# A change to a kernel

A Trainium2 kernel in raw Bass. Each change is traced through the code before it is run; then its result is given, and at the end why.

## The inputs

From the reference program:

~~~python
D_MODEL = 1024
BATCH = 1
SEQ = 1024
DEPTH = 1
CHUNK = 64
POOL_WIDTH = 1024
POOL_WINDOWS = (2, 4, 8, 16)
POOL_GROUPS = len(POOL_WINDOWS)
POOL_GROUP_WIDTH = POOL_WIDTH // POOL_GROUPS
HGRN_WIDTH = 1024
HGRN_EXPAND = 128
HGRN_HEADS = HGRN_WIDTH // HGRN_EXPAND
HGRN_HEAD_V = HGRN_WIDTH // HGRN_HEADS
MIX_WIDTH = POOL_WIDTH + HGRN_WIDTH
IN_WIDTH = 2 * POOL_WIDTH + 4 * HGRN_WIDTH
EPS = 1e-6
MIX_WIDTH_2 = D_MODEL
HEAD_DIM = 64
ATTN_WIDTH = MIX_WIDTH_2 // 2
ATTN_HEADS = ATTN_WIDTH // HEAD_DIM
SGU_WIDTH = MIX_WIDTH_2 - ATTN_WIDTH
SGU_GROUP_DIM = 64
SGU_GROUPS = SGU_WIDTH // SGU_GROUP_DIM
SGU_CHUNK = 128
DILATED_PATTERNS = ((128, 1), (512, 4), (2048, 16))
BLOCK_Q = 128
ROPE_THETA = 500000.0
ROT_DIM = HEAD_DIM // 4
ROT_HALF = ROT_DIM // 2
D_FF = ((8 * D_MODEL // 3 + 255) // 256) * 256
IN_PROJ_WIDTH = 3 * ATTN_WIDTH + 2 * SGU_WIDTH
RMS_EPS = 1e-6
LN_EPS = 1e-5
_drawn_inputs = setup_inputs
def setup_inputs(seed=0):
    out = dict(first_inputs(seed))
    for name, value in second_inputs(seed + 1).items():
        if name != "x":
            out[name + "_2"] = value
    return out
def setup_inputs(seed=0):
    import zlib
    import numpy as np
    out = dict(_drawn_inputs(seed))
    spreads = {}
    factors = {'ada_b': 3.178,
     'pool_scale': 12.975,
     'hgrn_norm_w': 10.055,
     'sgu_ln_gain_2': 6.401,
     'sgu_ln_bias_2': 35.819}
    for name, (base, spread) in spreads.items():
        noise = np.random.default_rng([zlib.crc32(name.encode()), seed]).standard_normal(out[name].shape)
        drawn = base * np.exp(spread * noise) if base else spread * noise
        out[name] = __import__('jax').numpy.asarray(drawn.astype(out[name].dtype))
    for name, factor in factors.items():
        out[name] = (out[name] * factor).astype(out[name].dtype)
    return out
~~~

## The kernel

This version passes the check below. Parts that the changes do not touch are left out, as marked.

~~~python
import math
from contextlib import ExitStack
import numpy as np
import concourse.bass as bass
import concourse.mybir as mybir
F32 = mybir.dt.float32
F32R = mybir.dt.float32r
I32 = mybir.dt.int32
ACT = mybir.ActivationFunctionType
ALU = mybir.AluOpType
AX = mybir.AxisListType
P = 128
D = 1024
S = 1024
KT = D // P
NT = S // P
HALF = 512
PAGE = 1024
HEADS = 8
SPANS = [64, 32, 16, 8, 4, 2, 1]
NL = len(SPANS)
POOL_WINDOWS = (2, 4, 8, 16)
GROUPS = 4
G_ORDER = [0, 2, 3, 1]
F_MIN = 1e-19
DH = 64
# ... lines 27 to 31 left out
FT = D_FF // P
EPS = 1e-6
LN_EPS = 1e-5
TWO_PI = 2 * math.pi
TWO_PI_HI = 6.28125
TWO_PI_LO = TWO_PI - TWO_PI_HI
# ... lines 38 to 44 stand in the diff
for _name, _n in VEC:
    VROW[_name] = VROWS
    VROWS += _n
U_HGRN = 0
U_POOL = U_HGRN + 4 * HEADS
U_OUT = U_POOL + 4 * GROUPS
U_IN2 = U_OUT + 16
# ... lines 52 to 55 left out
RAW = 4
TASKS = 13
SPAN_TASK = [4, 5, 6, 8, 9, 10, 11]
SPAN_SLOT = [3, 2, 3, 3, 2, 3, 2]
TASK_U, TASK_O, TASK_MS = 7, 12, 13
C_U, C_G, C_Q, C_F, C_V, C_GH = 0, 8, 16, 24, 32, 40
IN2_BLOCKS = [0, 4, 1, 2, 3]
B_IQ, B_IK, B_IV, B_IU, B_IVS = [IN2_BLOCKS.index(_b) for _b in range(5)]
N_SGU, N_SGU_SQ, N_SGU_NORM = 8, 17, 28
T_ORDER = [4, 5, 6, 7, 0, 1, 2, 3]
# ... lines 66 to 73 stand in the diff
    with ctx:
        def sb(name, shape, dt=F32):
            return ctx.enter_context(nc.sbuf_tensor(name, shape, dt))
        def sem(name):
            return ctx.enter_context(nc.semaphore(name))
        h_hi = sb("h_hi", [P, KT, S], F32R)
        h_lo = sb("h_lo", [P, KT, S], F32R)
        w_raw = sb("w_raw", [P, RAW, 1024])
        w_hi = sb("w_hi", [P, 2, 1024], F32R)
        w_lo = sb("w_lo", [P, 2, 1024], F32R)
        arena = sb("arena", [P, 27 * PAGE])
        ident = sb("ident", [P, P])
        ones = sb("ones", [P, P])
        cols = sb("cols", [P, VROWS])
        lvl_mask = sb("lvl_mask", [P, NL, 64], I32)
        st = sb("st", [P, 160])
        psum = ctx.enter_context(nc.psum_tensor("psum", [P, 8, HALF], F32))
        def page(i, n=1):
            return arena[:, i * PAGE:(i + n) * PAGE]
        def tiles(i, n=NT):
            return page(i, n).rearrange("p (t c) -> p t c", c=PAGE)
        def two_banks(slot):
            return psum[:, 2 * slot:2 * slot + 2, :].rearrange("p b n -> p (b n)")
        def half_bank(n, half):
            return 0 if n == 1 and half == 0 else 4
# ... lines 99 to 104 stand in the diff
        one_lb = st[:, 40:48]
        lb_tmp = st[:, 48:56]
        ss = st[:, 56:72]
        ms = st[:, 72:80]
        rstd = st[:, 80:88]
        end_decay = st[:, 88:96]
# ... lines 111 to 113 left out
        pos = st[:, 120:128]
        sums = st[:, 128:136]
        ms_half0 = st[:, 136:144]
        ms_pair = [st[:, 144 + 4 * i:148 + 4 * i] for i in range(2)]
        rstd_pair = [st[:, 152 + 4 * i:156 + 4 * i] for i in range(2)]
        den_ = page(26)[:, 0:AH * NT]
# ... lines 120 to 127 stand in the diff
        B_SIG, B_K, B_B, B_Q, B_QE, B_VT, B_V, B_KDT, B_KD, B_ATT = range(16, 26)
        B_SQ = 7
        B_S, B_D, B_KL = 2, (3, 4, 7), 5
        U_PAGES = [(16, 21), (17, 18)]
        S_A, S_B = 22, 24
        PW = [23, 19]
        RC = 20
        IDM = ident
        gate_row = page(GATE_ROW)
        mixp = [page(MIX + i) for i in range(16)]
        mix_ring = mixp[8:] + mixp[:8]
        Y = tiles(16)
        XR = tiles(0)
# ... lines 141 to 149 left out
        att_o = q_b
        POST_ROW = page(24)
        ROW_F = page(26)
        actp = [page(i) for i in range(FT)]
        y_half0 = page(22, 4).rearrange("p (t c) -> p t c", c=HALF)
        y_half1 = page(8, 4).rearrange("p (t c) -> p t c", c=HALF)
# ... lines 156 to 170 stand in the diff
                                                    sem("lf_done"), sem("b_done"))
        eb_done, end_done, dk_done, ek_done, kdec_done, qe_done = (
            sem("eb_done"), sem("end_done"), sem("dk_done"), sem("ek_done"), sem("kdec_done"), sem("qe_done"))
        d_done, e_done, kl_done, lvl_done, task_full = (sem("d_done"), sem("e_done"), sem("kl_done"),
                                                        sem("lvl_done"), sem("task_full"))
        v_done, kd_done, diag_done, pick_done, s_done = (sem("v_done"), sem("kd_done"), sem("diag_done"),
                                                         sem("pick_done"), sem("s_done"))
        sq_done, ln_done, rs_done, o1_done, o_done = (sem("sq_done"), sem("ln_done"), sem("rs_done"),
                                                      sem("o1_done"), sem("o_done"))
        pu_done, pgs_done, pg_done, win_step, pd_done, pm_full, pmix_done, pw_in, rc_in = (
            sem("pu_done"), sem("pgs_done"), sem("pg_done"), sem("win_step"), sem("pd_done"), sem("pm_full"),
            sem("pmix_done"), sem("pw_in"), sem("rc_in"))
        sp_hi, sp_lo, yb_full, ycp_done, ysq_done = (sem("sp_hi"), sem("sp_lo"), sem("yb_full"),
                                                     sem("ycp_done"), sem("ysq_done"))
        sum_done, res_step, res_done, spilled = sem("sum_done"), sem("res_step"), sem("res_done"), [sem("spilled0"), sem("spilled1")]
        in2_free, in2_full, lnrow_in, spat_in, bias_in, freq_in = (
            sem("in2_free"), sem("in2_full"), sem("lnrow_in"), sem("spat_in"), sem("bias_in"), sem("freq_in"))
        gelu_done, mean_done, var_done, lnorm = sem("gelu_done"), sem("mean_done"), sem("var_done"), sem("lnorm")
        tril_done, spat_full, spat_tr, sgu_full, sgu_done = (sem("tril_done"), sem("spat_full"), sem("spat_tr"),
                                                             sem("sgu_full"), sem("sgu_done"))
        rope_step, trig_done, rope_done = sem("rope_step"), sem("trig_done"), sem("rope_done")
        s_full, s_moved, max_done, p_done, pt_full, pt_done, pv_full, den_done, ao_done = (
            sem("s_full"), sem("s_moved"), sem("max_done"), sem("p_done"), sem("pt_full"), sem("pt_done"),
            sem("pv_full"), sem("den_done"), sem("ao_done"))
        gate_silu, act_done, out_sent, mixn_done = sem("gate_silu"), sem("act_done"), sem("out_sent"), sem("mixn_done")
        ln2_done = sem("ln2_done")
        block = ctx.enter_context(nc.Block())
        fm = lambda w: w[0].rearrange("(k p) (f c) -> f p k c", p=P, c=P)
        tm = lambda w: w[0].rearrange("(j k p) (n c) -> n j p k c", k=2, p=P, c=HALF)
        w_in_fm, gate_fm, up_fm = fm(ap["w_in"]), fm(ap["w_gate_2"]), fm(ap["w_up_2"])
# ... lines 201 to 206 stand in the diff
                src = src[0] if len(src.shape) > 2 else src
                if name == "sgu_b_spatial_2":
                    flat = src
# ... lines 210 to 226 stand in the diff
                return w_raw[:, s, :].rearrange("p (k c) -> p k c", c=HALF)
            def load(s, dst, src):
# ... lines 229 to 234 stand in the diff
                    load(s, slot_fm(s), w_in_fm[h + c])
            for i, g in enumerate(G_ORDER):
                for s in range(4):
# ... lines 238 to 247 stand in the diff
            for b, blk in enumerate(IN2_BLOCKS):
                for s in range(4):
                    sp.wait_ge(w_ready, U_IN2 + 4 * b + s - 3)
                    load(s, slot_tm(s), w_in2_tm[blk][s])
            for n in range(2):
                for s in range(4):
                    sp.wait_ge(w_ready, U_OUT2 + 4 * n + s - 3)
                    load(s, slot_tm(s), w_out2_tm[n][s])
            for t in range(NT):
                sp.wait_ge(tr_full, T_BASE[4])
                sp.wait_ge(spilled[0], 16 * NT)
                sp.dma_start(XR[:, t, :], x_mid[0][t]).then_inc(x_in[t], 16)
            with sp.Fori(0, FT // 2) as i:
                for s in range(4):
                    sp.wait_ge(w_ready, 4 * i + (U_GU + s - 3))
                    load(s, slot_fm(s), (gate_fm, up_fm)[s % 2][2 * i + s // 2])
            for j in range(FT):
                s = j % RAW
                sp.wait_ge(w_ready, U_DOWN + j - 3)
                load(s, slot_tm(s), down_tm[j // 11][j % 11])
            for t in range(NT):
                sp.wait_ge(sp_lo, 32 + FT + t + 1)
                sp.wait_ge(spilled[1], 16 * NT)
                sp.dma_start(XR[:, t, :], x_mid[1][t]).then_inc(x_in[t], 16)
            for a, t in enumerate(T_ORDER):
                sp.wait_ge(res_done, 2 * NT + a + 1)
                sp.dma_start(ap["out"][t], XR[:, t, :]).then_inc(out_sent, 16)
            sp.wait_ge(out_sent, 16 * NT)
# ... lines 276 to 297 left out
        def _(pe):
            def fm_half(c, out, half):
                o = out[:, half * HALF:(half + 1) * HALF]
                for k in range(KT):
                    wh = w_hi[:, c, k * P:(k + 1) * P]
                    wl = w_lo[:, c, k * P:(k + 1) * P]
                    xh = h_hi[:, k, half * HALF:(half + 1) * HALF]
                    xl = h_lo[:, k, half * HALF:(half + 1) * HALF]
                    pe.matmul(o, wh, xh, start=(k == 0), stop=False)
                    pe.matmul(o, wh, xl, start=False, stop=False)
                    mm = pe.matmul(o, wl, xh, start=False, stop=(k == KT - 1))
                return mm
            def fm_unit(c, out):
                fm_half(c, out, 0)
                return fm_half(c, out, 1)
            def tm_rows(c, kk, k, t, start, stop):
                xh = h_hi[:, k, t * P:(t + 1) * P]
                xl = h_lo[:, k, t * P:(t + 1) * P]
                wh = w_hi[:, c, kk * HALF:(kk + 1) * HALF]
                wl = w_lo[:, c, kk * HALF:(kk + 1) * HALF]
                pe.matmul(psum[:, t, :], xh, wh, start=start, stop=False)
                pe.matmul(psum[:, t, :], xh, wl, start=False, stop=False)
                return pe.matmul(psum[:, t, :], xl, wh, start=False, stop=stop)
            def transposes(n, src, order=range(KT), ready=None):
                for a, k in enumerate(order):
                    if ready is not None and ready[a]:
                        pe.wait_ge(*ready[a])
                    if a >= 2:
                        pe.wait_ge(hi_done, T_BASE[n] + a - 1)
                        pe.wait_ge(lo_done, T_BASE[n] + a - 1)
                    for t in range(NT):
                        o = two_banks(2 + a % 2)[:, t * P:(t + 1) * P]
                        mm = pe.transpose(o, src(t, k), ident[:])
                    mm.then_inc(tr_full, 1)
# ... lines 332 to 368 stand in the diff
                fm_unit(j % 2, out).then_inc(w_used, 1)
            def blocks128(x, i):
                return x[:, i * P:(i + 1) * P]
            def task_t0(h):
                pe.wait_ge(vt_done, h + 1)
                if not (type(h) is int and h == 0):
                    pe.wait_ge(ln_done, h)
                for i in range(NT):
                    mm = pe.transpose(blocks128(two_banks(2), i), blocks128(page(B_VT), i), ident[:])
                mm.then_inc(task_full, 1)
            def task_t1(h):
                pe.wait_ge(kdec_done, h + 1)
                if not (type(h) is int and h == 0):
                    pe.wait_ge(o1_done, h)
                for i in range(NT):
                    mm = pe.transpose(blocks128(two_banks(3), i), blocks128(page(B_KDT), i), ident[:])
                mm.then_inc(task_full, 1)
            def task_diag(h):
# ... lines 387 to 391 left out
                mm.then_inc(task_full, 1)
            def task_span(h, j):
                taken = [(kd_done, h + 1), (diag_done, h + 1), (pick_done, NL * h + 1), (pick_done, NL * h + 3),
                         (s_done, (NT - 1) * h + NT - 1), (pick_done, NL * h + 4), (pick_done, NL * h + 5)][j]
                pe.wait_ge(*taken)
# ... lines 397 to 400 left out
                mm.then_inc(task_full, 1)
# ... lines 402 to 407 left out
            def task_o(h):
# ... lines 409 to 415 left out
                mm.then_inc(task_full, 1)
            def task_ms(h):
# ... lines 418 to 420 left out
                mm.then_inc(task_full, 1)
            def head(h, z):
# ... lines 423 to 438 left out
                task_u(h)
                z(2, 1)
                task_span(h, 3)
                z(3, 0)
                task_span(h, 4)
# ... lines 444 to 453 stand in the diff
                    pe.wait_ge((vt_done, q_done, sig_done, g_done)[j], it + j // 2)
                    pe.wait_ge(w_ready, 4 * it + (j + 1))
                mm = fm_half(j % 2, two_banks(j % 2), half)
                if half:
                    mm.then_inc(w_used, 1)
            head(0, lambda j, half: z_half(1, j, half))
            with pe.Fori(2, HEADS) as it:
                head(it - 1, lambda j, half: z_half(it, j, half))
# ... lines 462 to 485 left out
            def pool_half(j, half):
                if half == 0:
                    pool_slot(0, j)
                    pe.wait_ge(w_ready, U_POOL + j + 1)
# ... lines 490 to 659 left out
            pe.wait_ge(xn_done, 2 * NT + 4)
# ... lines 661 to 665 left out
            pe.wait_ge(xn_done, 3 * NT)
# ... lines 667 to 669 left out
            transpose_half(4, 0, range(4, KT))
            taken(T_END)
            fm_half(0, two_banks(0), 0).then_inc(w_used, 1)
            fm_half(1, two_banks(1), 0).then_inc(w_used, 1)
            def gu_unit(i, j, first):
                if not first:
                    pe.wait_ge(gate_silu if j % 2 == 0 else act_done, 2 * i + (j // 2 - 1))
                pe.wait_ge(w_ready, 4 * i + (U_GU + j + 1))
                fm_unit(j % 2, two_banks(j)).then_inc(w_used, 1)
            for j in (2, 3):
                gu_unit(0, j, True)
            with pe.Fori(1, FT // 2) as i:
                for j in range(4):
                    gu_unit(i, j, False)
            pe.wait_ge(act_done, FT)
            stage_ring(2, U_DOWN, 32, 11)
        @block.scalar
        def _(act):
            A = act.activation
            def copy(out, in_):
# ... lines 690 to 699 stand in the diff
                        act.wait_ge(ss_done, n + t)
                    A(junk, src(t), ACT.Square, accum_out=ss[:, t:t + 1]).then_inc(ss_done, 1)
            def root(m):
                act.wait_ge(ms_done, m + 1)
                A(ms, ms, ACT.Sqrt).then_inc(sqrt_done, 1)
            def take_hi(n, mul=None, add=None, order=range(KT)):
                for a, k in enumerate(order):
                    act.wait_ge(tr_full, T_BASE[n] + a + 1)
                    src = two_banks(2 + a % 2)
                    if mul is None:
                        copy(h_hi[:, k, :], src).then_inc(hi_done, 1)
                    else:
                        A(h_hi[:, k, :], src, ACT.Identity, scale=mul(k), bias=add(k) if add else 0.0).then_inc(hi_done, 1)
            def take_hi_half(n, half, mul):
                for k in range(KT):
# ... lines 715 to 729 stand in the diff
                A(page(B_D[j % 3]), page(B_D[j % 3]), ACT.Exp).then_inc(e_done, 1)
            def front(it, z0):
                act.wait_ge(w_used, z0 + 1)
                if not (type(it) is int and it == 0):
                    act.wait_ge(fc_done, it)
                A(page(B_SIG), two_banks(0), ACT.Sigmoid).then_inc(sig_done, 1)
            def gate_sig(it):
                act.wait_ge(w_used, 4 * it + 2)
                A(mix_slot(it), two_banks(1), ACT.Sigmoid).then_inc(gsig_done, 1)
            def log_f(it):
                act.wait_ge(fc_done, it + 1)
                A(bB, bB, ACT.Ln).then_inc(lf_done, 1)
            def decays(it):
                act.wait_ge(b_done, it + 1)
                A(end_decay, bB.rearrange("p (c t) -> p c t", t=P)[:, :, P - 1], ACT.Exp).then_inc(end_done, 1)
                act.wait_ge(dk_done, it + 1)
                A(page(B_KDT), page(B_KDT), ACT.Exp).then_inc(ek_done, 1)
            def take_q(it, z0):
                act.wait_ge(w_used, z0 + 4)
                if not (type(it) is int and it == 0):
                    act.wait_ge(lvl_done, NL * it)
                copy(page(B_Q), two_banks(1)).then_inc(q_done, 1)
            def take_v(it, z0):
                act.wait_ge(w_used, z0 + 3)
                copy(vt, two_banks(0)).then_inc(vt_done, 1)
            def begin(h):
# ... lines 756 to 760 left out
                A(qe, bB, ACT.Exp).then_inc(eb_done, 1)
            def take_vk(h):
                act.wait_ge(task_full, TASKS * h + 1)
# ... lines 764 to 841 left out
            def y_square(e, n, i, t, u_last):
# ... lines 843 to 848 left out
                A((page(24)[:, 0:HALF], JUNK3, h_hi[:, 7, 0:HALF])[e], psum[:, t, :], ACT.Square,
                  accum_out=ss[:, 8 * n + t:8 * n + t + 1]).then_inc(ysq_done, 1)
# ... lines 851 to 920 left out
            for n in range(N + 2):
                if n >= 2:
                    pt_copy(n - 2)
                if n < N:
                    w = (n // AH + 1) * P
                    act.wait_ge(max_done, n + 1)
                    A(probs[n % 4][:, 0:w], probs[n % 4][:, 0:w], ACT.Exp, bias=neg_max[:, n % 8:n % 8 + 1],
                      accum_out=den_[:, n:n + 1]).then_inc(p_done, 1)
# ... lines 929 to 957 left out
            for r in range(4):
# ... lines 959 to 961 left out
                A(ms_pair[r % 2][:, 0:2], ms_pair[r % 2][:, 0:2], ACT.Sqrt).then_inc(sqrt_done, 1)
        @block.vector
        def _(dve):
            TT, TS, STT = dve.tensor_tensor, dve.tensor_scalar, dve.scalar_tensor_tensor
            def mean_square(src, width, eps):
                TS(ms, src, 1.0 / width, eps, ALU.mult, ALU.add).then_inc(ms_done, 1)
            def invert(m):
                dve.wait_ge(sqrt_done, m + 1)
                dve.reciprocal(rstd, ms).then_inc(rstd_done, 1)
                dve.wait_ge(rstd_done, m + 1)
            def stats(m, src, width, eps):
                mean_square(src, width, eps)
                invert(m)
            def take_lo(n, mul=None, add=None, order=range(KT)):
                for a, k in enumerate(order):
                    dve.wait_ge(hi_done, T_BASE[n] + a + 1)
                    src = two_banks(2 + a % 2)
                    hi = h_hi[:, k, :].bitcast(F32)
                    if mul is None:
                        TT(h_lo[:, k, :], src, hi, ALU.subtract).then_inc(lo_done, 1)
                    elif add is None:
                        STT(h_lo[:, k, :], src, mul(k), hi, ALU.mult, ALU.subtract).then_inc(lo_done, 1)
                    else:
                        if k:
                            dve.wait_ge(lo_done, T_BASE[n] + k)
                        TS(page(JUNK0), src, mul(k), add(k), ALU.mult, ALU.add).then_inc(lo_tmp, 1)
                        dve.wait_ge(lo_tmp, k + 1)
                        TT(h_lo[:, k, :], page(JUNK0), hi, ALU.subtract).then_inc(lo_done, 1)
            def take_lo_half(n, half, mul):
                for k in range(KT):
                    dve.wait_ge(hi_done, T_BASE[n] + KT * (1 - half) + k + 1)
                    at = h_hi[:, k, half * HALF:(half + 1) * HALF].bitcast(F32)
# ... lines 994 to 1036 stand in the diff
                dve.wait_ge(gsig_done, it + 1)
                m = arena[:, bass.ds((MIX + 8 + it) * PAGE, PAGE)]
                TT(m, m, two_banks(1), ALU.mult).then_inc(g_done, 1)
            def gate_f(it):
                dve.wait_ge(sig_done, it + 1)
                dve.wait_ge(lb_step, 5)
                i = it
                TS(sig, sig, one_lb[:, bass.ds(i, 1)], lb[:, bass.ds(i, 1)], ALU.mult, ALU.add).then_inc(f_done, 1)
                dve.wait_ge(f_done, it + 1)
                TS(kk_, sig, -1.0, 1.0, ALU.mult, ALU.add).then_inc(k_done, 1)
                TS(bb, sig, F_MIN, None, ALU.max).then_inc(fc_done, 1)
            def decay_sums(it, last=None):
                dve.wait_ge(lf_done, it + 1)
                if last is not None:
                    dve.wait_ge(task_full, last)
                for c in range(NT):
                    x = dve.tensor_tensor_scan(b_chunks[:, c, :], ones[:], b_chunks[:, c, :], 0.0, ALU.mult, ALU.add)
                x.then_inc(b_done, 1)
            def decayed_keys(it):
                dve.wait_ge(b_done, it + 1)
                kdt = page(B_KDT)
                TT(kdt.rearrange("p (c t) -> p c t", t=P), b_chunks[:, :, P - 1:P].to_broadcast([P, NT, P]), b_chunks, ALU.subtract).then_inc(dk_done, 1)
                dve.wait_ge(ek_done, it + 1)
                TT(kdt, kdt, kk_, ALU.mult).then_inc(kdec_done, 1)
            def halves(x, w):
                return x.rearrange("p (n u w) -> p n u w", u=2, w=w)
            def span_d(h, j):
# ... lines 1064 to 1066 left out
                if j >= 3:
                    dve.wait_ge(task_full, TASKS * h + SPAN_TASK[j - 3])
                TT(d[:, :, 1, :], b4[:, :, 1, :], ref, ALU.subtract)
                TT(d[:, :, 0, :], ref, b4[:, :, 0, :], ALU.subtract).then_inc(d_done, 1)
# ... lines 1071 to 1105 left out
            def spans(h, gate, f):
# ... lines 1107 to 1115 left out
                TT(qe, qe, qq, ALU.mult).then_inc(qe_done, 1)
# ... lines 1117 to 1121 left out
                dve.wait_ge(task_full, TASKS * h + 3)
                TT(att3, two_banks(2).rearrange("p (i t) -> p i t", t=P), ident[:].rearrange("p (a t) -> p a t", a=1).to_broadcast([P, NT, P]), ALU.mult).then_inc(diag_done, 1)
# ... lines 1124 to 1142 left out
            def back_3(h):
                dve.wait_ge(rs_done, h + 1)
                t1 = page(B_ATT)
                STT(t1, two_banks(3), col("hgrn_norm_w"), page(B_SQ), ALU.mult, ALU.mult).then_inc(o1_done, 1)
                dve.wait_ge(o1_done, h + 1)
                dve.wait_ge(g_done, h + 1)
                m = arena[:, bass.ds((MIX + 8 + h) * PAGE, PAGE)]
# ... lines 1150 to 1155 stand in the diff
                def next_f():
                    gate_f(it)
                    decay_sums(it, TASKS * (it - 1) + SPAN_TASK[6])
                spans(it - 1, lambda: gate_g(it), next_f)
                decayed_keys(it)
            step(1)
            with dve.Fori(2, HEADS) as it:
                step(it)
            def pool_gate(g, j):
                dve.wait_ge(pgs_done, 2 * g + j + 1)
                m = mixp[2 * G_ORDER[g] + j]
                TT(m, m, two_banks(1), ALU.mult).then_inc(pg_done, 1)
# ... lines 1168 to 1172 left out
            def window(g, c):
                dve.wait_ge(pu_done, 2 * g + c + 1)
                u = page(U_PAGES[g % 2][c])
                src, w = u, 1
                for a in range(G_ORDER[g] + 1):
                    dst = page((S_A, S_B)[a % 2])
                    dve.tensor_copy(dst[:, 0:w], src[:, 0:w]).then_inc(win_step, 1)
                    steps[0] += 1
                    wstep(TT(dst[:, w:S], src[:, w:S], src[:, 0:S - w], ALU.add))
                    src, w = dst, 2 * w
                dve.wait_ge(rc_in, 16)
                wstep(TT(src[:, 0:w], src[:, 0:w], page(RC)[:, 16 * G_ORDER[g]:16 * G_ORDER[g] + w], ALU.mult))
                TT(u[:, 0:w], src[:, 0:w], u[:, 0:w], ALU.subtract).then_inc(win_step, 1)
                steps[0] += 1
                STT(u[:, w:S], src[:, w:S], 1.0 / w, u[:, w:S], ALU.mult, ALU.subtract).then_inc(pd_done, 1)
                dve.wait_ge(pd_done, 2 * g + c + 1)
            def pool_out(g):
                for dt in range(2):
                    dve.wait_ge(pm_full, 2 * g + dt + 1)
                    dve.wait_ge(pg_done, 2 * g + dt + 1)
                    m = mixp[2 * G_ORDER[g] + dt]
# ... lines 1194 to 1206 stand in the diff
                for a, src in enumerate(srcs):
                    j = j0 + a // 2
                    k = 2 * (j % 2) + a % 2
                    dve.wait_ge(sp_hi, s0 + a + 1)
                    TT(h_lo[:, k, :], src, h_hi[:, k, :].bitcast(F32), ALU.subtract).then_inc(sp_lo, 1)
            def half0_rows(e, y, row):
                for t in range(NT):
                    dve.wait_ge(ysq_done, 16 * e + t + 1)
                    TT(y(t), psum[:, t, :], row[:, 0:HALF], ALU.mult).then_inc(ycp_done, 1)
                TS(ms_half0, ss[:, 0:NT], 1.0 / D, EPS, ALU.mult, ALU.add).then_inc(sum_done, 1)
            def residual_pairs(e, done, y, row, n=None, mul=None):
                for r in range(5 if n is not None else 4):
                    m, rs = ms_pair[r % 2], rstd_pair[r % 2]
                    if r < 4:
                        for a, t in enumerate(PAIRS[r]):
                            dve.wait_ge(ysq_done, 16 * e + NT + 2 * r + a + 1)
                            TT(y(t)[-1][:, -HALF:], psum[:, t, :], row[:, HALF:D], ALU.mult).then_inc(ycp_done, 1)
                        dve.wait_ge(sum_done, e + 1)
                        t0 = PAIRS[r][0]
                        x = STT(m[:, 0:2], ss[:, NT + t0:NT + t0 + 2], 1.0 / D, ms_half0[:, t0:t0 + 2], ALU.mult, ALU.add)
                    if r and n is not None:
                        dve.wait_ge(ss_done, done + 2 * r)
# ... lines 1229 to 1233 left out
                    dve.reciprocal(rs[:, cs], m[:, cs]).then_inc(rstd_done, 1)
# ... lines 1235 to 1237 left out
                    if r and n is not None:
                        for a, t in enumerate(PAIRS[r - 1]):
                            TS(Y[:, t, :], XR[:, t, :], rs[:, 2 + a:3 + a], None, ALU.mult).then_inc(xn_done, 1)
# ... lines 1241 to 1341 left out
            def attended(m):
# ... lines 1343 to 1346 left out
                for a in range(2):
                    o = att_o[:, i, hh * 256:(hh + 1) * 256].rearrange("p (e a d) -> p e a d", a=2, d=DH)[:, :, a, :]
                    src = psum[:, 6 + hh, :].rearrange("p (e a x d) -> p e a x d", a=2, x=2, d=DH)[:, :, a, a, :]
# ... lines 1350 to 1394 left out
def constants():
# ... lines 1396 to 1403 left out
    bias = np.where(n > 0, np.log(np.maximum(n, 1)), NEG).astype(np.float32)
# ... lines 1405 to 1432 left out
~~~

## The check

Each version is built for the chip and then run in the instruction-level simulator with its race detector on. The run must end, and the outputs must be finite and agree with the reference within bounds. A version can fail by a data race, a semaphore race, a deadlock, NaN or inf, wrong values, a read of memory that it has not written, or a refusal by the build. The simulator fills memory that was never written with NaN and refuses most reads of bytes that still belong to an earlier tile.

## Change 1, to the kernel above

~~~diff
--- before.py
+++ after.py
@@ -38,7 +38,7 @@
 PI_IN = 3.1415925
 ROPE_STEPS = 17
 NEG = -1e30
-VEC = [("c", 8), ("ada_b", 24), ("norm_pre_w", 8), ("pool_scale", 8), ("hgrn_lower_bounds", 8),
+VEC = [("ada_b", 24), ("norm_pre_w", 8), ("pool_scale", 8), ("hgrn_lower_bounds", 8),
        ("hgrn_norm_w", 1), ("pre_mix_norm_2", 8), ("attn_out_norm_2", 4), ("sgu_out_norm_2", 4),
        ("pre_ffn_norm_2", 8), ("sgu_b_spatial_2", 8)]
 VROW, VROWS = {}, 0
@@ -66,8 +66,8 @@
 PAIRS = [T_ORDER[2 * _r:2 * _r + 2] for _r in range(NT // 2)]
 M_NORM, M_LN, M_SGU, M_ATT = 0, 6, 7, 8
 M_RES = [1, 9, 14]
-T_BASE = [0, KT, 3 * KT, 4 * KT, 5 * KT]
-T_END = 7 * KT
+T_BASE = [0, 2 * KT, 4 * KT, 5 * KT, 6 * KT]
+T_END = 8 * KT
 MIX2_ORDER = [4, 5, 6, 7, 0, 1, 2, 3]
 def program(nc, ap):
     ctx = ExitStack()
@@ -99,6 +99,7 @@
         def col(name, i=0, n=1):
             return cols[:, VROW[name] + i:VROW[name] + i + n]
         silu_c = st[:, 0:8]
+        c_col = silu_c
         mod = st[:, 8:24]
         mul_a = st[:, 24:32]
         lb = st[:, 32:40]
@@ -120,8 +121,9 @@
         X0 = 0
         ADA = 8
         ACC = 17
-        JUNK0 = 20
-        ADAB = 21
+        GATE_W = [9, 10, 11, 12, 13, 14, 15, 24]
+        JUNK0, JUNK1 = 20, 21
+        ADAB = 22
         GATE_ROW = 26
         NPOST = 25
         MIX = 0
@@ -156,15 +158,17 @@
         x_mid = [nc.dram_tensor(f"x_mid{i}", [NT, P, D], F32, kind="Internal").ap() for i in range(2)]
         raw_in = [sem(f"raw_in{i}") for i in range(RAW)]
         w_rounded, w_ready, w_used = sem("w_rounded"), sem("w_ready"), sem("w_used")
-        const_in, vec_in, pos_in, row_in = sem("const_in"), sem("vec_in"), sem("pos_in"), sem("row_in")
+        c_in, const_in, vec_in, pos_in, row_in = sem("c_in"), sem("const_in"), sem("vec_in"), sem("pos_in"), sem("row_in")
         x_in = [sem(f"x_in{t}") for t in range(NT)]
-        ada_in = [sem(f"ada_in{i}") for i in range(3)]
+        ada_in = [sem(f"ada_in{i}") for i in range(4)]
+        gate_in, gate_acc = sem("gate_in"), sem("gate_acc")
         ones_set, vec_t, cols_done = sem("ones_set"), sem("vec_t"), sem("cols_done")
         silu_done, ada_acc, mod_mm, mod_done = sem("silu_done"), sem("ada_acc"), sem("mod_mm"), sem("mod_done")
         lb_step, lb_exp = sem("lb_step"), sem("lb_exp")
         ss_done, ms_done, sqrt_done, rstd_done = sem("ss_done"), sem("ms_done"), sem("sqrt_done"), sem("rstd_done")
         xn_done, tr_full, hi_done, lo_tmp, lo_done = (sem("xn_done"), sem("tr_full"), sem("hi_done"),
                                                       sem("lo_tmp"), sem("lo_done"))
+        whole_done = sem("whole_done")
         sig_done, gsig_done, g_done, vt_done, q_done = (sem("sig_done"), sem("gsig_done"), sem("g_done"),
                                                         sem("vt_done"), sem("q_done"))
         f_done, k_done, fc_done, lf_done, b_done = (sem("f_done"), sem("k_done"), sem("fc_done"),
@@ -201,6 +205,13 @@
         w_out_tm, w_in2_tm, w_out2_tm, down_tm = tm(ap["w_out"]), tm(ap["w_in_2"]), tm(ap["w_out_2"]), tm(ap["w_down_2"])
         @block.sync
         def _(sp):
+            ada_v = ap["ada_w"][0].rearrange("(k p) n -> k p n", p=P)
+            def load_ada(k):
+                sp.dma_start(page(ADA + 2 * (k % 4), 2), ada_v[k][:, 0:2 * D]).then_inc(ada_in[k % 4], 16)
+            sp.dma_start(c_col, ap["c"].rearrange("a (k p) -> p (a k)", p=P), allow_slow_non_contiguous=True).then_inc(c_in, 16)
+            for k in range(4):
+                load_ada(k)
+            sp.dma_start(ident[:], ap["k_ident"]).then_inc(const_in, 16)
             for name, n in VEC:
                 r = VROW[name]
                 src = ap[name]
@@ -210,17 +221,10 @@
                 else:
                     flat = src.rearrange("a (r c) -> (a r) c", c=P)
                 sp.dma_start(arena[r:r + n, JUNK0 * PAGE:JUNK0 * PAGE + P], flat).then_inc(vec_in, 16)
-            sp.dma_start(pos.bitcast(I32), ap["positions_2"][0].rearrange("(t p) -> p t", p=P), allow_slow_non_contiguous=True).then_inc(pos_in, 16)
-            sp.dma_start(ident[:], ap["k_ident"]).then_inc(const_in, 16)
             sp.dma_start(lvl_mask[:], ap["k_level_mask"]).then_inc(const_in, 16)
-            ada_v = ap["ada_w"][0].rearrange("(k p) n -> k p n", p=P)
-            for k in range(KT):
-                if k >= 3:
-                    sp.wait_ge(ada_acc, k - 2)
-                sp.dma_start(page(ADA + 3 * (k % 3), 3), ada_v[k]).then_inc(ada_in[k % 3], 16)
-                if k == 2:
-                    sp.dma_start(arena[0:1, ADAB * PAGE:(ADAB + 1) * PAGE], ap["ada_b"][0:1, 2 * D:3 * D]).then_inc(row_in, 16)
-                    sp.dma_start(page(NPOST), ap["norm_post_w"][0].partition_broadcast(P)).then_inc(row_in, 16)
+            for k in range(4, KT):
+                sp.wait_ge(ada_acc, k - 3)
+                load_ada(k)
             def slot_fm(s):
                 return w_raw[:, s, :].rearrange("p (k c) -> p k c", c=P)
             def slot_tm(s):
@@ -229,6 +233,12 @@
                 sp.dma_start(dst, src).then_inc(raw_in[s], 16)
             for s, c in enumerate((C_F, C_GH, C_V, C_Q)):
                 load(s, slot_fm(s), w_in_fm[c])
+            sp.dma_start(pos.bitcast(I32), ap["positions_2"][0].rearrange("(t p) -> p t", p=P), allow_slow_non_contiguous=True).then_inc(pos_in, 16)
+            sp.dma_start(arena[0:1, ADAB * PAGE:(ADAB + 1) * PAGE], ap["ada_b"][0:1, 2 * D:3 * D]).then_inc(row_in, 16)
+            sp.dma_start(page(NPOST), ap["norm_post_w"][0].partition_broadcast(P)).then_inc(row_in, 16)
+            sp.wait_ge(ada_acc, KT)
+            for k in range(KT):
+                sp.dma_start(page(GATE_W[k]), ada_v[k][:, 2 * D:3 * D]).then_inc(gate_in, 16)
             with sp.Fori(1, HEADS) as h:
                 for s, c in enumerate((C_F, C_GH, C_V, C_Q)):
                     sp.wait_ge(w_ready, 4 * h + s - 3)
@@ -238,10 +248,9 @@
                     sp.wait_ge(w_ready, U_POOL + 4 * i + s - 3)
                     load(s, slot_fm(s), w_in_fm[2 * g + s // 2 + (C_U, C_G)[s % 2]])
             for n in range(2):
-                with sp.Fori(0, 2) as j:
-                    for s in range(4):
-                        sp.wait_ge(w_ready, 4 * j + (U_OUT + 8 * n + s - 3))
-                        load(s, slot_tm(s), w_out_tm[n][4 - 4 * j + s])
+                for j in range(8):
+                    sp.wait_ge(w_ready, U_OUT + 8 * n + j - 3)
+                    load(j % RAW, slot_tm(j % RAW), w_out_tm[n][(j + 4) % 8])
             for t in range(NT):
                 sp.wait_ge(sp_lo, 24 + t + 1)
                 sp.dma_start(XR[:, t, :], ap["x"][0, t * P:(t + 1) * P, :]).then_inc(x_in[t], 16)
@@ -332,37 +341,30 @@
             def taken(n):
                 pe.wait_ge(hi_done, n)
                 pe.wait_ge(lo_done, n)
-            def transpose_half(n, half, ks):
+            def transpose_half(n, half, ks, src=None):
                 for k in ks:
                     i = T_BASE[n] + KT * (1 - half) + k
                     if i - T_BASE[n] >= 4:
                         taken(i - 3)
                     for a in range(4):
                         t = 4 * half + a
-                        mm = pe.transpose(psum[:, half_bank(n, half) + k % 4, a * P:(a + 1) * P], Y[:, t, k * P:(k + 1) * P], ident[:])
+                        mm = pe.transpose(psum[:, half_bank(n, half) + k % 4, a * P:(a + 1) * P], (Y if src is None else src)[:, t, k * P:(k + 1) * P], ident[:])
                     mm.then_inc(tr_full, 1)
             def ready(u):
                 pe.wait_ge(w_ready, u + 1)
             pe.wait_ge(vec_in, 16 * len(VEC))
             pe.wait_ge(const_in, 32)
-            pe.transpose(psum[:, 4, 0:VROWS], arena[0:VROWS, JUNK0 * PAGE:JUNK0 * PAGE + P], ident[0:VROWS, 0:VROWS]).then_inc(vec_t, 1)
+            pe.transpose(psum[:, 1, 0:VROWS], arena[0:VROWS, JUNK0 * PAGE:JUNK0 * PAGE + P], ident[0:VROWS, 0:VROWS]).then_inc(vec_t, 1)
+            x0 = tiles(X0)
+            pe.wait_ge(xn_done, NT)
+            transpose_half(0, 1, range(4), x0)
             pe.wait_ge(ada_acc, KT)
             pe.wait_ge(ones_set, 1)
-            acc = page(ACC, 3)
+            acc = page(ACC, 2)
             for f in range(16):
-                mm = pe.matmul(psum[:, 5, f:f + 1], acc[:, f * P:(f + 1) * P], ones[:, 0:1], start=True, stop=True)
+                mm = pe.matmul(psum[:, 0, f:f + 1], acc[:, f * P:(f + 1) * P], ones[:, 0:1], start=True, stop=True)
             mm.then_inc(mod_mm, 1)
-            pe.wait_ge(row_in, 32)
-            for n in range(2):
-                pe.matmul(psum[:, n, :], ones[:], acc[:, 2 * D + n * HALF:2 * D + (n + 1) * HALF], start=True, stop=False)
-                mm = pe.matmul(psum[:, n, :], ones[0:1, :], arena[0:1, ADAB * PAGE + n * HALF:ADAB * PAGE + (n + 1) * HALF],
-                               start=False, stop=True)
-            mm.then_inc(mod_mm, 1)
-            pe.wait_ge(xn_done, NT)
-            pe.wait_ge(mod_done, 3)
-            x0 = tiles(X0)
-            transposes(0, lambda t, k: x0[:, t, k * P:(k + 1) * P])
-            taken(KT)
+            transpose_half(0, 1, range(4, KT), x0)
             V, KD, ATTN, SST = page(B_V), page(B_KD), page(B_ATT), page(B_S)
             def z_unit(u, j, out):
                 pe.wait_ge(w_ready, u + 1)
@@ -444,10 +446,26 @@
                 task_span(h, 5)
                 z(3, 1)
                 task_span(h, 6)
-            for j in range(4):
-                if j >= 2:
-                    pe.wait_ge(sig_done, 1)
-                    pe.wait_ge(g_done, 1)
+            taken(KT)
+            pe.wait_ge(mod_done, 1)
+            ready(0)
+            fm_half(0, two_banks(0), 1)
+            transpose_half(0, 0, range(4), x0)
+            ready(1)
+            fm_half(1, two_banks(1), 1)
+            transpose_half(0, 0, range(4, KT), x0)
+            taken(T_BASE[1])
+            fm_half(0, two_banks(0), 0).then_inc(w_used, 1)
+            fm_half(1, two_banks(1), 0).then_inc(w_used, 1)
+            pe.wait_ge(gate_acc, KT)
+            pe.wait_ge(row_in, 32)
+            for n in range(2):
+                pe.matmul(psum[:, 6 + n, :], ones[:], page(GATE_W[0])[:, n * HALF:(n + 1) * HALF], start=True, stop=False)
+                mm = pe.matmul(psum[:, 6 + n, :], ones[0:1, :], arena[0:1, ADAB * PAGE + n * HALF:ADAB * PAGE + (n + 1) * HALF],
+                               start=False, stop=True)
+            mm.then_inc(mod_mm, 1)
+            for j in (2, 3):
+                pe.wait_ge((sig_done, g_done)[j - 2], 1)
                 z_unit(j, j, two_banks(j % 2))
             def z_half(it, j, half):
                 if half == 0:
@@ -690,10 +708,8 @@
                 return A(out, in_, ACT.Copy)
             for t in range(NT):
                 act.dma_start(tiles(X0)[:, t, :], ap["x"][0, t * P:(t + 1) * P, :]).then_inc(x_in[t], 16)
-            act.wait_ge(cols_done, 1)
-            A(silu_c, col("c", 0, 8), ACT.Silu).then_inc(silu_done, 1)
-            act.wait_ge(lb_step, 1)
-            A(lb_tmp, lb_tmp, ACT.Exp).then_inc(lb_exp, 1)
+            act.wait_ge(c_in, 16)
+            A(silu_c, c_col, ACT.Silu).then_inc(silu_done, 1)
             def squares(n, src, junk, count):
                 for t in range(NT):
                     if n + t:
@@ -715,15 +731,25 @@
                     act.wait_ge(tr_full, T_BASE[n] + KT * (1 - half) + k + 1)
                     A(h_hi[:, k, half * HALF:(half + 1) * HALF], psum[:, half_bank(n, half) + k % 4, :], ACT.Identity,
                       scale=mul(k)).then_inc(hi_done, 1)
-            act.wait_ge(vec_t, 1)
             for t in range(NT):
                 act.wait_ge(x_in[t], 16)
                 if t:
                     act.wait_ge(ss_done, t)
-                A(page(JUNK0), tiles(X0)[:, t, :], ACT.Square, accum_out=ss[:, t:t + 1]).then_inc(ss_done, 1)
-            root(0)
+                A(page(JUNK1), tiles(X0)[:, t, :], ACT.Square, accum_out=ss[:, t:t + 1]).then_inc(ss_done, 1)
+            root(M_NORM)
+            act.wait_ge(lb_step, 1)
+            A(lb_tmp, lb_tmp, ACT.Exp).then_inc(lb_exp, 1)
             act.wait_ge(mod_done, 2)
-            take_hi(0, lambda k: mul_a[:, k:k + 1], lambda k: mod[:, k:k + 1])
+            for half in (1, 0):
+                for k in range(KT):
+                    i = KT * (1 - half) + k
+                    act.wait_ge(tr_full, i + 1)
+                    src = psum[:, half_bank(0, half) + k % 4, :]
+                    A(h_hi[:, k, half * HALF:(half + 1) * HALF], src, ACT.Identity, scale=mul_a[:, k:k + 1], bias=mod[:, k:k + 1]).then_inc(hi_done, 1)
+                    if k % 2:
+                        if i >= 2:
+                            act.wait_ge(lo_done, i - 1)
+                        A(page(JUNK0)[:, HALF:D], src, ACT.Identity, scale=mul_a[:, k:k + 1], bias=mod[:, k:k + 1]).then_inc(whole_done, 1)
             bB, qe, vt = page(B_B), page(B_QE), page(B_VT)
             def span_exp(h, j):
                 act.wait_ge(d_done, NL * h + j + 1)
@@ -994,43 +1020,62 @@
                     STT(h_lo[:, k, half * HALF:(half + 1) * HALF], psum[:, half_bank(n, half) + k % 4, :], mul(k), at,
                         ALU.mult, ALU.subtract).then_inc(lo_done, 1)
             dve.memset(ones[:], 1.0).then_inc(ones_set, 1)
-            dve.wait_ge(vec_t, 1)
-            dve.tensor_copy(cols[:], psum[:, 4, 0:VROWS]).then_inc(cols_done, 1)
-            dve.wait_ge(cols_done, 1)
-            TT(lb_tmp, col("hgrn_lower_bounds", 0, 8), col("hgrn_lower_bounds", 0, 8), ALU.subtract).then_inc(lb_step, 1)
-            dve.wait_ge(lb_exp, 1)
-            dve.reciprocal(lb, lb_tmp).then_inc(lb_step, 1)
-            dve.wait_ge(lb_step, 2)
-            TT(lb_tmp, lb_tmp, lb, ALU.mult).then_inc(lb_step, 1)
-            dve.wait_ge(lb_step, 3)
-            TT(lb, lb_tmp, lb_tmp, ALU.subtract).then_inc(lb_step, 1)
-            dve.wait_ge(lb_step, 4)
-            TS(one_lb, lb, -1.0, 1.0, ALU.mult, ALU.add).then_inc(lb_step, 1)
+            def small_vectors():
+                dve.wait_ge(vec_t, 1)
+                dve.tensor_copy(cols[:], psum[:, 1, 0:VROWS]).then_inc(cols_done, 1)
+                dve.wait_ge(cols_done, 1)
+                TT(lb_tmp, col("hgrn_lower_bounds", 0, 8), col("hgrn_lower_bounds", 0, 8), ALU.subtract).then_inc(lb_step, 1)
+                dve.wait_ge(lb_exp, 1)
+                dve.reciprocal(lb, lb_tmp).then_inc(lb_step, 1)
+                dve.wait_ge(lb_step, 2)
+                TT(lb_tmp, lb_tmp, lb, ALU.mult).then_inc(lb_step, 1)
+                dve.wait_ge(lb_step, 3)
+                TT(lb, lb_tmp, lb_tmp, ALU.subtract).then_inc(lb_step, 1)
+                dve.wait_ge(lb_step, 4)
+                TS(one_lb, lb, -1.0, 1.0, ALU.mult, ALU.add).then_inc(lb_step, 1)
             dve.wait_ge(silu_done, 1)
-            acc = page(ACC, 3)
+            acc = page(ACC, 2)
             x0 = tiles(X0)
             for k in range(KT):
-                if k == 4:
+                if k == 6:
+                    small_vectors()
+                if k == 5:
                     dve.wait_ge(ss_done, NT)
-                    stats(0, ss[:, 0:8], D, EPS)
-                    for t in range(NT):
+                    stats(M_NORM, ss[:, 0:8], D, EPS)
+                    for t in T_ORDER:
                         TS(x0[:, t, :], x0[:, t, :], rstd[:, t:t + 1], None, ALU.mult).then_inc(xn_done, 1)
-                dve.wait_ge(ada_in[k % 3], 16 * (k // 3 + 1))
-                w = page(ADA + 3 * (k % 3), 3)
+                dve.wait_ge(ada_in[k % 4], 16 * (k // 4 + 1))
+                w = page(ADA + 2 * (k % 4), 2)
                 if k == 0:
                     TS(acc, w, silu_c[:, 0:1], None, ALU.mult).then_inc(ada_acc, 1)
                 else:
                     dve.wait_ge(ada_acc, k)
                     STT(acc, w, silu_c[:, k:k + 1], acc, ALU.mult, ALU.add).then_inc(ada_acc, 1)
             dve.wait_ge(mod_mm, 1)
-            TT(mod, psum[:, 5, 0:16], col("ada_b", 0, 16), ALU.add).then_inc(mod_done, 1)
+            TT(mod, psum[:, 0, 0:16], col("ada_b", 0, 16), ALU.add).then_inc(mod_done, 1)
             dve.wait_ge(mod_done, 1)
             STT(mul_a, mod[:, 8:16], 1.0, col("norm_pre_w", 0, 8), ALU.add, ALU.mult).then_inc(mod_done, 1)
             dve.wait_ge(mod_done, 2)
-            dve.wait_ge(mod_mm, 2)
-            dve.wait_ge(row_in, 32)
-            TT(gate_row, two_banks(0), page(NPOST), ALU.mult).then_inc(mod_done, 1)
-            take_lo(0, lambda k: mul_a[:, k:k + 1], lambda k: mod[:, k:k + 1])
+            for half in (1, 0):
+                for k in range(KT):
+                    i = KT * (1 - half) + k
+                    dve.wait_ge(hi_done, i + 1)
+                    if k % 2:
+                        dve.wait_ge(whole_done, i // 2 + 1)
+                        x = page(JUNK0)[:, HALF:D]
+                    else:
+                        if i:
+                            dve.wait_ge(lo_done, i - 1)
+                        x = page(JUNK0)[:, 0:HALF]
+                        TS(x, psum[:, half_bank(0, half) + k % 4, :], mul_a[:, k:k + 1], mod[:, k:k + 1], ALU.mult, ALU.add).then_inc(lo_tmp, 1)
+                        dve.wait_ge(lo_tmp, i // 2 + 1)
+                    TT(h_lo[:, k, half * HALF:(half + 1) * HALF], x, h_hi[:, k, half * HALF:(half + 1) * HALF].bitcast(F32), ALU.subtract).then_inc(lo_done, 1)
+            gate_sum = page(GATE_W[0])
+            dve.wait_ge(gate_in, 16 * KT)
+            TS(gate_sum, gate_sum, silu_c[:, 0:1], None, ALU.mult).then_inc(gate_acc, 1)
+            for k in range(1, KT):
+                dve.wait_ge(gate_acc, k)
+                STT(gate_sum, page(GATE_W[k]), silu_c[:, k:k + 1], gate_sum, ALU.mult, ALU.add).then_inc(gate_acc, 1)
             sig, kk_, bb, qq, qe = page(B_SIG), page(B_K), page(B_B), page(B_Q), page(B_QE)
             b_chunks = bb.rearrange("p (c t) -> p c t", t=P)
             def gate_g(it):
@@ -1150,6 +1195,9 @@
                 TT(m, m, t1, ALU.mult).then_inc(o_done, 1)
             gate_f(0)
             gate_g(0)
+            dve.wait_ge(mod_mm, 2)
+            dve.wait_ge(row_in, 32)
+            TT(gate_row, two_banks(3), page(NPOST), ALU.mult).then_inc(mod_done, 1)
             decay_sums(0)
             decayed_keys(0)
             def step(it):
@@ -1194,13 +1242,16 @@
                     STT(m, two_banks(2 + dt), col("pool_scale", 2 * G_ORDER[g] + dt), m, ALU.mult, ALU.mult).then_inc(pmix_done, 1)
             h = HEADS - 1
             spans(h, lambda: pool_gate(0, 0), lambda: pool_gate(0, 1))
-            back_3(h)
+            dve.wait_ge(task_full, TASKS * h + TASK_O)
             window(0, 0)
             window(0, 1)
+            back_3(h)
+            pool_gate(1, 0)
             for g in range(1, GROUPS):
                 for c in range(2):
                     window(g, c)
-                    pool_gate(g, c)
+                    if g > 1 or c:
+                        pool_gate(g, c)
                 pool_out(g - 1)
             pool_out(GROUPS - 1)
             def ring_lo(s0, u0, srcs, j0=0):
~~~

### Trace

1. The diff, hunk by hunk.
 - `VEC` loses "c".
 - `T_BASE`/`T_END` are renumbered.
 - `c_col` aliases `silu_c` (st 0:8).
 - Pages: `GATE_W` is 9..15 and 24, JUNK0 20, JUNK1 21, ADAB 22.
 - New semaphores are `c_in`, a fourth `ada_in`, `gate_in`, `gate_acc` and `whole_done`.
 - SP loads ada in two-page slots, then the first weights, then rows and gate columns. The w_out Fori is unrolled.
 - PE: the vector transpose goes to bank 1, mod to bank 0, x transposes in halves to banks 4..7, the gate matmul to banks 6 and 7. The first two units run half by half.
 - ACT: Silu in place, squares into JUNK1, half-wise hi plus a second copy for odd k.
 - DVE: `small_vectors` at k=6, norm at k=5, half-wise lo, `gate_sum`, gate row after `gate_g(0)`.
 - DVE tail: windows before `back_3`, `pool_gate(1, 0)` earlier.

2. Vectors. The rows are 24+8+8+8+1+8+4+4+8+8 = 81, inside 128 partitions. `vec_in` is awaited at 16*len(VEC), which follows the list. `c` arrives by its own DMA; ACT waits `c_in` 16, writes `silu_c`, and DVE reads it after `silu_done`. `const_in` still totals 32 and PE waits 32. No printed reader of `col("c")` remains.

3. Ada slots. Slot k%4 covers pages 8+2(k%4) and the next, so 8..15. For k=4, SP waits `ada_acc` 1, after DVE has read slot 0; for k=7 it waits 4. DVE waits `ada_in[k % 4]` at 16, then 32 from k=4. The second DMA on each semaphore is issued only after the first was consumed, so no wait can be met by mixed increments. ACC uses pages 17 and 18, 2048 columns, and 16 blocks of 128 fit exactly.

4. Gate columns. Does a DMA into pages 9..15 overrun the ada slots? `sp.wait_ge(ada_acc, KT)` precedes them, and page 24 has no earlier printed user. All eight share `gate_in`, awaited once at 128, the full total. DVE accumulates with `gate_acc` 1..8 and PE waits 8. Page 9 is next written by `gate_sig(1)`, which waits `w_used` 6; PE raises that after the gate matmul in its own order. Page 8, written for head 0, is not in `GATE_W`. Page 22 (ADAB) becomes B_V after task 1 of head 0, also after the gate matmul. Closed.

5. Count of tr/hi/lo. For n=0, i = KT*(1-half)+k runs 0..15, so stage 1 begins at 16. Old bases were 0, 8, 24, 32, 40, end 56; the new are each 8 higher after the first. That is consistent.

6. Banks in the x transposes. `half_bank(0, half)` gives 4 for both halves. i=4 goes to bank 4 after `taken(1)`; i=8 to bank 4 after `taken(5)`; i=15 to bank 7 after `taken(12)`. Does `taken` cover ACT's second read for odd k? DVE's odd subtraction waits `whole_done` i//2+1 (i=1: 1, i=7: 4, i=15: 8), so `lo_done` follows that read. For even k DVE reads the bank after `hi_done` i+1, while ACT is on the next bank; ACT cannot return to the same bank before `lo_done` i+1 lets PE refill it. No two engines share a bank.

7. JUNK0. The upper half is rewritten by ACT for i=3 after `lo_done` 2, when item 1 has been subtracted. The lower half for i=2 waits `lo_done` 1, so item 0 is finished. `lo_tmp` is awaited at 1, 2, ..., 8 for i=0, 2, ..., 14. The vector rows sit in columns 0:128 of the same page; their transpose is finished because DVE waited `vec_t`. JUNK1 (21) becomes `vt`, written by ACT after `w_used` 3; the last square is ordered by `ss_done`, `ms_done`.

8. Start-up deadlock. PE needs `xn_done` 8 from DVE's k=5, which needs ACT's squares and `root`. Then DVE's k=6 needs `vec_t`, already issued by PE before the xn wait, and `lb_exp`, which ACT issues after root on `lb_step` 1. `ada_acc` 8 then frees the mod matmul; `mod_done` 2 frees ACT's hi; PE's k=4 transpose waits on that. No cycle.

9. First units. `fm_half(0, two_banks(0), 1)` writes bank 1 and reads columns 512..1023 of h, after `taken(8)`. Bank 1's vector rows were copied and bank 0's mod read before `mod_done` 1, which PE awaits. The first halves follow `taken(16)` and give `w_used` 1 and 2. Unit 2 refills banks 0,1 after `sig_done`, whose reader is ACT alone; unit 3 waits `g_done`, whose order follows ACT's gate sigmoid too. Both narrowed waits hold.

10. Gate row. PE writes banks 6,7 after `taken(16)`. DVE waits `mod_mm` 2 after `gate_g(0)`, whose inputs come from units 0 and 1 already issued. Could `task_t1(0)` overwrite `two_banks(3)`? It waits `kdec_done` 1, raised by a later instruction on DVE, whose queue the Trainium skill's PSUM page calls strict FIFO. Page 25 is read before DVE builds the attention tile there.

11. w_out. Old indices were 4,5,6,7,0,1,2,3; `(j + 4) % 8` gives the same, with waits U_OUT+8n+j-3 as before.

12. Tail. Windows write pages 22 and 24, V and KD of head 7. `task_full` 13*7+12 = 103 covers the last V and KD readers, given PE's order. `win_step` order is unchanged. `back_3` still reads `two_banks(3)`; can pool matmuls overwrite it now that `pd_done` comes earlier? The PE lines are left out. DVE's order of gates of group 1 before `pool_out(0)` fits units 4..7 preceding the mix of group 0, and unit 7 would need `pg_done` 3, which follows `back_3`. The `rc_in` load's wait is left out too; a wait there on `o_done` would hang, but nothing printed shows one.

13. `pool_gate(1, 0)` before `window(1, 0)` waits `pgs_done` 3. Unit 5 needs `pg_done` 2, already given, so it does not hinge on the skipped window. Its counts stay in order.

14. Nothing printed fails. The riskiest new access is DVE's read of `two_banks(3)` in `back_3` after the windows; the order through `pg_done` most likely closes it. The remaining risk lies in left-out waits on the pool pages and on numbers tied to the first stage. The forecast is a pass.

Verdict before the run: it passes the check (chance of passing: 77 in 100).

### Result

The version passed the check.

## Why change 1 passed

A near version deadlocked:

~~~text
DeadlockException: Deadlock detected!
simulate(): machine quiescent with 46 timeline(s) still parked — deadlock:
  core 0 I-435: parked on SemWait { wait: SyncWait { sync_type: semaphore, id: 106, ant_name: Some("w_used"), wait_mode: sem_ge_imm, wait_value: Some(1), wait_reg: None }, receive_overhead_ns: 35 }
  core 0 I-502: parked on SemWait { wait: SyncWait { sync_type: semaphore, id: 139, ant_name: Some("xn_done"), wait_mode: sem_ge_imm, wait_value: Some(8), wait_reg: None }, receive_overhead_ns: 29 }
  core
~~~

From that version to this one:

~~~diff
--- before.py
+++ after.py
@@ -1038,5 +1038,5 @@
             x0 = tiles(X0)
             for k in range(KT):
-                if k == 4:
+                if k == 6:
                     small_vectors()
                 if k == 5:
~~~

The easiest place to break was the order between DVE's two start-up blocks and ACT. ACT issues `root(M_NORM)` first, which waits for `ms_done` 1. Only then does it wait for `lb_step` 1 and issue the Exp that raises `lb_exp`. On DVE, `ms_done` is raised inside `stats(M_NORM, ...)`, at `if k == 5:`, while `small_vectors()` stops at `dve.wait_ge(lb_exp, 1)`. With `if k == 6:` the statistics come first, so ACT passes its root and reaches the Exp before DVE depends on it.

The near version had `if k == 4:`. DVE would wait for `lb_exp` before raising `ms_done`, and ACT would wait for `ms_done` before raising `lb_exp`. This closes a cycle. The normalised x is never written, so I-502 is parked on `xn_done` 8, likely PE's `pe.wait_ge(xn_done, NT)`. I-435, parked on `w_used` 1, follows because no unit can start. The printed part of the message does not show the `lb_exp` or `ms_done` waits, but the one differing line pins the cycle. The rule comes from the code: each engine meets its waits in its own order.

In the kernel before the change, ACT issued the Exp before `root(0)`, so `small_vectors`' lines could stand first on DVE.

The trace in hindsight. The forecast was right. Step 8 decided it: DVE's k=5 norm needs root, and "Then DVE's k=6 needs `vec_t`" and `lb_exp`, "which ACT issues after root". That is the order the near version reversed. Step 14 put the main risk in `back_3` rather than here. Step 12 rested on left-out lines for `two_banks(3)`, its `pg_done` 3 claim and the `rc_in` load. Step 13's `pg_done` 2 claim did so too. The pass settles for the simulator that no wait there on `o_done` hangs the kernel and that no race was found on those banks. The chip was not run.

To carry over. When a change moves one engine's start-up block past another and reorders the partner engine too, list the waits and increments of both in queue order and check that each wait's producer does not sit behind a wait on the waiting engine's later work.
